# A change to a kernel

A Trainium2 kernel in Tile. Each change is traced through the code before it is run; then its result is given, and at the end why.

## The inputs

From the reference program:

~~~python
D_MODEL = 1024
BATCH = 1
SEQ = 256
DEPTH = 2
N_MIXERS = 2
HEAD_DIM = 64
MIX_WIDTH = D_MODEL
MEM_HEADS = 4
MEM_WIDTH = MEM_HEADS * HEAD_DIM
TOK_WIDTH = MIX_WIDTH - MEM_WIDTH
MEM_LEN = 256
S5_GROUP_CH = 16
S5_GROUPS = TOK_WIDTH // S5_GROUP_CH
S5_STATE = 64
DT_MIN = 0.001
DT_MAX = 0.1
MOBA_HEADS = TOK_WIDTH // HEAD_DIM
MOBA_BLOCK = 256
MOBA_TOPK = 3
Q_CHUNK = 32
FFN_HIDDEN = -(-(8 * D_MODEL) // (3 * 256)) * 256
N_S5_LAYERS = (DEPTH + 1) // 2
N_MOBA_LAYERS = DEPTH // 2
RMS_EPS = 1e-6
NEG_INF = -1e30
kernel_name = "hybrid_s5_moba_memory_trunk"
~~~

The reference program's inputs, by name, type and shape:

~~~text
x: float32 [1, 256, 1024]
mem: float32 [1, 256, 1024]
mem_norm_g: float32 [1024]
w_mem_kv: float32 [1024, 512]
mix_norm_g: float32 [2, 1024]
s5_w_in: float32 [1, 1024, 1024]
s5_lambda_re: float32 [1, 48, 64]
s5_lambda_im: float32 [1, 48, 64]
s5_log_dt: float32 [1, 48]
s5_b_re: float32 [1, 48, 64, 16]
s5_b_im: float32 [1, 48, 64, 16]
s5_c_re: float32 [1, 48, 16, 64]
s5_c_im: float32 [1, 48, 16, 64]
s5_d: float32 [1, 768]
s5_w_glu: float32 [1, 768, 768]
s5_b_glu: float32 [1, 768]
moba_w_in: float32 [1, 1024, 2560]
w_out: float32 [2, 1024, 1024]
ffn_norm_g: float32 [2, 1024]
w_gate: float32 [2, 1024, 2816]
w_up: float32 [2, 1024, 2816]
w_down: float32 [2, 2816, 1024]
final_norm_g: float32 [1024]
~~~

## The kernel

This version passes the check below.

~~~python
import math
from contextlib import ExitStack
import numpy as np
import concourse.bass as bass
import concourse.tile as tile
from concourse import mybir
F32 = mybir.dt.float32
F32R = mybir.dt.float32r
I32 = mybir.dt.int32
AF = mybir.ActivationFunctionType
ALU = mybir.AluOpType
AX = mybir.AxisListType
PSUM = bass.MemoryType.PSUM
P = 128
D = 1024
KT = D // P
T = 256
HID = 2816
FT = HID // P
NPAIR = 24
NG = 48
CH = 4
NCH = T // CH
HEADS = 12
MEMH = 4
EPS = 1e-6
BIG = 1e33
MAGIC = 12582912.0
SLOPES = [float(np.float32(2.0 ** (-8.0 * (n + 1) / HEADS))) for n in range(HEADS)]
C_ID = 0
C_MASK = 128
C_SGN = 130
C_E = 131
C_J = 163
C_N = 227
UNIT = 4
NU = NPAIR // UNIT
G_MEM, G_MIX0, G_MIX1, G_FFN0, G_FFN1, G_FIN = (8 * i for i in range(6))
P_BG = 48
P_D = 54
P_LR = 78
P_LI = 126
P_DT = 174
P_N = 222
def f32(ap):
    return ap.bitcast(F32)
class Trunk:
    def __init__(self, ctx, tc, I, O):
        self.ctx, self.tc, self.nc, self.I, self.O = ctx, tc, tc.nc, I, O
        self.chunks, self.loaded, self.queue = [], [], []
        self.n_load = 0
    def pool(self, ctx, name, bufs=1, **k):
        return ctx.enter_context(self.tc.tile_pool(name=name, bufs=bufs, reuse_waits="tile", **k))
    def rings(self, ctx, nm, raw, hi):
        self.raw, self.whi, self.wlo = (self.pool(ctx, nm + k, n) for k, n in
                                        (("raw", raw), ("hi", hi), ("lo", hi)))
        self.n_raw = raw
    def banks(self, ctx, nm, **banks):
        for k, n in banks.items():
            setattr(self, "ps_" + k, self.pool(ctx, nm + k, n, space=PSUM))
    def bank(self, kind):
        return getattr(self, "ps_" + kind).tile([P, 512], F32, tag=kind, name=kind)
    def plan(self, name, idx, shape, eng="av"):
        self.chunks.append((name, idx, shape, eng))
    def load_w(self, n=1):
        for _ in range(n):
            if self.n_load < self.stop:
                name, idx, (a, b), eng = self.chunks[self.n_load]
                self.n_load += 1
                raw = self.raw.tile([P, a * b], F32, tag="raw", name="raw")
                self.nc.sync.dma_start(out=raw, in_=self.I[name][idx])
                self.loaded.append((raw, b, eng))
    def split_w(self):
        nc = self.nc
        if not self.loaded:
            self.load_w()
        if not self.loaded:
            return
        raw, b, eng = self.loaded.pop(0)
        n = raw.shape[1]
        hi = self.whi.tile([P, n], F32R, tag="whi", name="whi")
        lo = self.wlo.tile([P, n], F32R, tag="wlo", name="wlo")
        if eng[0] == "a":
            nc.scalar.activation(out=hi, in_=raw, func=AF.Copy)
        else:
            nc.gpsimd.tensor_scalar(hi, raw, 1.0, 0.0, op0=ALU.mult, op1=ALU.add)
        e = nc.vector if eng[1] == "v" else nc.gpsimd
        e.tensor_sub(out=lo, in0=raw, in1=f32(hi))
        self.queue.append((hi.rearrange("p (a b) -> p a b", b=b), lo.rearrange("p (a b) -> p a b", b=b)))
        if len(self.loaded) < self.n_raw:
            self.load_w()
    def weights(self, ahead=2):
        while len(self.queue) < 1 + ahead and (self.loaded or self.n_load < self.stop):
            self.split_w()
        hi, lo = self.queue.pop(0)
        return [(hi[:, k], lo[:, k]) for k in range(hi.shape[1])]
    def mm3(self, out, lhs, rhs, first=True, last=True):
        n = len(lhs)
        mm = self.nc.tensor.matmul
        for i, ((ah, al), (bh, bl)) in enumerate(zip(lhs, rhs)):
            mm(out, ah, bh, start=(first and i == 0), stop=False)
            mm(out, ah, bl, start=False, stop=False)
            mm(out, al, bh, start=False, stop=(last and i == n - 1))
    def square(self, sums, x, k):
        nc = self.nc
        if k == 0:
            sums.append(self.tmp.tile([P, T], F32, tag="acc", name="acc"))
            nc.scalar.activation(out=sums[0], in_=x, func=AF.Square)
            return
        s = self.tmp.tile([P, T], F32, tag="sq", name="sq")
        nc.scalar.activation(out=s, in_=x, func=AF.Square)
        if k == KT - 1:
            sums.append(s)
        else:
            nc.gpsimd.tensor_add(out=sums[0], in0=sums[0], in1=s)
    def rstd_col(self, sums, nm):
        nc, v = self.nc, self.nc.vector
        ps = self.bank("pv")
        for h in range(2):
            for i, s in enumerate(sums):
                nc.tensor.matmul(ps[:, h:h + 1], s[:, h * P:(h + 1) * P], self.ones[:, 0:1],
                                 start=(i == 0), stop=(i == len(sums) - 1))
        x = self.small.tile([P, 2], F32, tag="rs_v", name="rs_v")
        y = self.small.tile([P, 2], F32, tag=nm, name=nm)
        w = self.small.tile([P, 2], F32, tag="rs_w", name="rs_w")
        v.tensor_scalar(x, ps[:, 0:2], 1.0 / D, EPS, op0=ALU.mult, op1=ALU.add)
        v.tensor_single_scalar(w.bitcast(I32), x.bitcast(I32), 1, op=ALU.arith_shift_right)
        v.tensor_scalar(y.bitcast(I32), w.bitcast(I32), -1, 1597463007, op0=ALU.mult, op1=ALU.add)
        for it in range(3):
            v.tensor_mul(w, y, y)
            v.scalar_tensor_tensor(w, x, -0.5, w, op0=ALU.mult, op1=ALU.mult)
            v.scalar_tensor_tensor(y, w, 1.5, y, op0=ALU.add, op1=ALU.mult)
        return y
    def rstd_row(self, rcol, nm, n=1, eighth=False):
        nc = self.nc
        d = self.tmp.tile([P, 2, P], F32, tag="diag", name="diag", bufs=1)
        for h in range(2):
            nc.vector.tensor_scalar_mul(d[:, h], self.ident, rcol[:, h:h + 1])
        ps = self.bank("pv")
        nc.tensor.matmul(ps[:, 0:T], self.ones, d.rearrange("p a b -> p (a b)"), start=True, stop=True)
        r = self.act.tile([P, n, T], F32, tag=nm, name=nm)
        for i in range(n):
            nc.scalar.activation(out=r[:, i], in_=ps[:, 0:T], func=AF.Copy)
        if eighth:
            r8 = self.act.tile([P, T], F32, tag=nm + "8", name=nm + "8")
            nc.scalar.activation(out=r8, in_=ps[:, 0:T], func=AF.Copy, scale=0.125)
            return r, r8
        return r
    def scaled(self, x, g, nm):
        nc = self.nc
        h = self.act.tile([P, T], F32R, tag=nm + "h", name=nm + "h")
        l = self.act.tile([P, T], F32R, tag=nm + "l", name=nm + "l")
        nc.scalar.activation(out=h, in_=x, func=AF.Copy, scale=g)
        nc.vector.scalar_tensor_tensor(l, x, g, f32(h), op0=ALU.mult, op1=ALU.subtract)
        return h, l
    def split(self, h, l, x):
        self.nc.scalar.activation(out=h, in_=x, func=AF.Copy)
        self.nc.vector.tensor_sub(out=l, in0=x, in1=f32(h))
    def gcol(self, off, k):
        return self.par[:, off + k:off + k + 1]
    def proj(self, xs, w, ps=None):
        ps = self.bank("mm")[:, :T] if ps is None else ps
        self.mm3(ps, w, xs)
        return ps
    def tok_part(self, ps, xs, part):
        w = self.weights()
        n = len(w)
        for h in range(2):
            t = slice(h * P, (h + 1) * P)
            self.mm3(ps[h], [(a[:, t], b[:, t]) for a, b in xs[part * n:part * n + n]], w, part == 0, part == 1)
    def v_evac(self, ps, rc, dst):
        nc = self.nc
        for h in range(2):
            o = ps[h].rearrange("p (a b) -> p a b", a=4)
            c = rc[:, h:h + 1]
            nc.scalar.activation(out=dst[:, h, :, 0], in_=o, func=AF.Copy, scale=c)
            nc.vector.scalar_tensor_tensor(dst[:, h, :, 1], o, c, f32(dst[:, h, :, 0]),
                                           op0=ALU.mult, op1=ALU.subtract)
    def qk_evac(self, pool, ps, r, nm, bufs, keep=False):
        if keep:
            t = pool.tile([P, T], F32, tag=nm + "f", name=nm + "f", bufs=bufs)
        else:
            t = self.tmp.tile([P, T], F32, tag="ev", name="ev")
        self.nc.vector.tensor_mul(t, ps, r)
        h = pool.tile([P, T], F32R, tag=nm + "h", name=nm + "h", bufs=bufs)
        l = pool.tile([P, T], F32R, tag=nm + "l", name=nm + "l", bufs=bufs)
        self.split(h, l, t)
        return h, l, t
    class Head:
        pass
    def mem_heads(self, out):
        hs = []
        for pr in range(2):
            for e in range(2):
                h = self.Head()
                h.slope, h.q, h.k, h.e = None, self.mq[pr], self.mk[pr], e
                h.vt, h.hd, h.out = self.mv, 2 * pr + e, out[pr]
                hs.append(h)
        return hs
    def moba_heads(self, p, q, k, vt, out):
        hs = []
        for e in range(2):
            h = self.Head()
            h.slope, h.q, h.k, h.e = SLOPES[2 * p + e], q, k, e
            h.vt, h.hd, h.out = vt, (2 * p + e) % 4, out
            hs.append(h)
        return hs
    def alibi(self, h):
        if h is not None and h.slope is not None:
            h.sb = self.ap.tile([P, 384], F32, tag="sb", name="sb", bufs=3)
            self.nc.gpsimd.tensor_scalar(h.sb, self.dist, -h.slope, 1.0, op0=ALU.mult, op1=ALU.mult)
    def lane(self, new, mid, old, kind="sc"):
        nc, v = self.nc, self.nc.vector
        mm = nc.tensor.matmul
        if new is not None:
            h = new
            r = slice(64 * h.e, 64 * h.e + 64)
            qh, ql, qf = h.q
            kh, kl, kf = h.k
            h.s = s = self.bank(kind)
            if h.slope is None:
                h.blocks = [(0, slice(0, T)), (1, slice(T, 2 * T))]
                h.order, h.n0 = [0, 2, 1, 3], 0
                for i, c in h.blocks:
                    t = slice(i * P, (i + 1) * P)
                    self.mm3(s[:, c], [(qh[r, t], ql[r, t])], [(kh[r], kl[r])])
            else:
                h.blocks = [(0, slice(0, P)), (1, slice(P, P + T))]
                h.order, h.n0 = [0, 1, 2], P
                mm(s[:, 0:P], qf[r, 0:P], kf[r, 0:P], start=True, stop=True)
                self.mm3(s[:, P:P + T], [(qh[r, P:T], ql[r, P:T])], [(kh[r], kl[r])])
        if mid is not None:
            h = mid
            n = len(h.order) * P
            tp = self.bank("tp")
            for i, c in enumerate(h.order):
                nc.tensor.transpose(tp[:, i * P:(i + 1) * P], h.p[:, c * P:(c + 1) * P], self.ident)
            h.ph = self.tmp.tile([P, 512], F32R, tag="ph", name="ph")
            h.pl = self.tmp.tile([P, 512], F32R, tag="pl", name="pl")
        if old is not None:
            h = old
            n = len(h.order) * P
            o = self.bank("pv")
            w = [h.vt[:, k, h.hd].rearrange("p a b -> p (a b)") for k in range(2)]
            mm(o[:, 0:T], w[0], h.ph[:, 0:T], start=True, stop=False)
            mm(o[:, 0:T], w[0], h.pl[:, 0:T], start=False, stop=False)
            mm(o[:, h.n0:T], w[1], h.ph[:, T:n], start=False, stop=False)
            mm(o[:, h.n0:T], w[1], h.pl[:, T:n], start=False, stop=True)
        if new is not None:
            h = new
            nm = self.small.tile([P, 2], F32, tag="nm", name="nm")
            if h.slope is None:
                src = h.s
                v.tensor_reduce(nm, src.rearrange("p (a b) -> p a b", a=2), axis=AX.X, op=ALU.max, negate=True)
            else:
                src = h.sb
                mx = self.small.tile([P, 2], F32, tag="mx", name="mx")
                for i, c in h.blocks:
                    v.tensor_tensor_reduce(out=src[:, c], in0=src[:, c], in1=h.s[:, c], scale=1.0, scalar=-3e38,
                                           op0=ALU.add, op1=ALU.max, accum_out=mx[:, i:i + 1])
                v.tensor_scalar_mul(nm, mx, -1.0)
            sm = self.small.tile([P, 2], F32, tag="sm", name="sm")
            h.p = self.tmp.tile([P, 512], F32, tag="p", name="p")
            for i, c in h.blocks:
                nc.scalar.activation(out=h.p[:, c], in_=src[:, c], func=AF.Exp, bias=nm[:, i:i + 1],
                                     accum_out=sm[:, i:i + 1])
        if mid is not None:
            h = mid
            n = len(h.order) * P
            nc.scalar.activation(out=h.ph[:, :n], in_=tp[:, :n], func=AF.Copy)
            v.tensor_sub(out=h.pl[:, :n], in0=tp[:, :n], in1=f32(h.ph[:, :n]))
        if new is not None:
            h = new
            ri = self.small.tile([P, 2], F32, tag="ri", name="ri")
            v.reciprocal(ri, sm)
            for i, c in h.blocks:
                v.tensor_scalar_mul(h.p[:, c], h.p[:, c], ri[:, i:i + 1])
        if old is not None:
            h = old
            r = slice(64 * h.e, 64 * h.e + 64)
            if h.e == 0:
                self.ot = self.tmp.tile([P, T], F32, tag="otile", name="otile")
            t = self.tmp.tile([P, T], F32, tag="ot", name="ot")
            nc.scalar.activation(out=t[r], in_=o[64:128, 0:T], func=AF.Copy)
            v.tensor_add(out=self.ot[r], in0=o[0:64, 0:T], in1=t[r])
            if h.e == 1:
                self.split(*h.out, self.ot)
    def st(self, *shape, keep=False):
        i = self._n = getattr(self, "_n", -1) + 1
        if shape == (5, NG) and not keep:
            self._w = getattr(self, "_w", -1) + 1
            return self.yp.tile([P, 5, NG], F32, name=f"st{i}", tag=f"y{self._w}")
        if not shape and not keep:
            k = self._s = getattr(self, "_s", -1) + 1
            if k < 10:
                if k % 5 == 0:
                    self._t = self.yp.tile([P, 5, NG], F32, name=f"st{i}", tag=f"y{4 + k // 5}")
                return self._t[:, k % 5]
        return self.s5s.tile([P, *(shape or (NG,))], F32, name=f"st{i}", tag=f"st{i}")
    def exp_front(self, x):
        nc, v = self.nc, self.nc.vector
        t, k, r, th = (self.st() for _ in range(4))
        v.tensor_scalar(t, x, 1.4426950408889634, MAGIC, op0=ALU.mult, op1=ALU.add)
        v.tensor_scalar(k, t, MAGIC, -127.0, op0=ALU.subtract, op1=ALU.max)
        v.tensor_scalar_min(k, k, 128.0)
        v.scalar_tensor_tensor(r, k, -0.693145751953125, x, op0=ALU.mult, op1=ALU.add)
        v.scalar_tensor_tensor(r, k, -1.42860682030941723e-06, r, op0=ALU.mult, op1=ALU.add)
        nc.scalar.activation(out=th, in_=r, func=AF.Tanh, scale=0.5)
        v.tensor_scalar(t.bitcast(I32), k, 127.0, 8388608.0, op0=ALU.add, op1=ALU.mult)
        return t, th
    def exp_back(self, t, th):
        v = self.nc.vector
        n, d = self.st(), self.st()
        v.tensor_scalar_add(n, th, 1.0)
        v.tensor_scalar(d, th, -1.0, 1.0, op0=ALU.mult, op1=ALU.add)
        v.reciprocal(d, d)
        v.tensor_mul(n, n, d)
        v.tensor_mul(n, n, t)
        return n
    def s5_coef(self):
        nc, v = self.nc, self.nc.vector
        par, con = self.par, self.con
        lr, li, ldt = par[:, P_LR:P_LR + NG], par[:, P_LI:P_LI + NG], par[:, P_DT:P_DT + NG]
        sgn = con[:, C_SGN:C_SGN + 1]
        self.halfpi, self.nsgn, self.sc2pi = (self.st(1, keep=True) for _ in range(3))
        PR, PI = self.st(5, NG, keep=True), self.st(5, NG, keep=True)
        self.PR, self.PI = PR, PI
        self.WR, self.WI = self.st(CH, NG, keep=True), self.st(CH, NG, keep=True)
        self.m4, self.f4 = self.st(keep=True), self.st(keep=True)
        e1 = self.exp_front(ldt)
        AR, AI = self.st(5, NG), self.st(5, NG)
        w1, w2 = self.st(5, NG), self.st(5, NG)
        v.memset(AR[:, 4], 1.0)
        v.memset(AI[:, 4], 0.0)
        v.memset(self.halfpi, math.pi / 2)
        v.tensor_scalar_mul(self.nsgn, sgn, -1.0)
        v.tensor_scalar_mul(self.sc2pi, sgn, -6.283185)
        yield
        dt = self.exp_back(*e1)
        x, th = self.st(), self.st()
        v.tensor_mul(x, lr, dt)
        v.tensor_mul(th, li, dt)
        e2 = self.exp_front(x)
        t, r, ab, sn, cs = (self.st() for _ in range(5))
        v.tensor_scalar(t, th, 1.0 / (2 * math.pi), MAGIC, op0=ALU.mult, op1=ALU.add)
        v.tensor_scalar_sub(t, t, MAGIC)
        v.scalar_tensor_tensor(r, t, -6.28125, th, op0=ALU.mult, op1=ALU.add)
        v.scalar_tensor_tensor(r, t, -1.9350051879882812e-03, r, op0=ALU.mult, op1=ALU.add)
        v.scalar_tensor_tensor(r, t, -3.01991598196757e-07, r, op0=ALU.mult, op1=ALU.add)
        v.tensor_scalar(r, r, 3.1415925, -3.1415925, op0=ALU.min, op1=ALU.max)
        nc.scalar.activation(out=ab, in_=r, func=AF.Abs)
        nc.scalar.activation(out=sn, in_=r, func=AF.Sin)
        nc.scalar.activation(out=cs, in_=ab, func=AF.Sin, scale=-1.0, bias=self.halfpi)
        v.tensor_scalar_mul(self.f4, r, 2.0 / math.pi)
        yield
        mag = self.exp_back(*e2)
        den, nr, fr, fi, u1, u2 = (self.st() for _ in range(6))
        v.tensor_mul(u1, mag, mag)
        v.tensor_mul(self.m4, u1, u1)
        v.tensor_mul(u1, lr, lr)
        v.tensor_mul(u2, li, li)
        v.tensor_add(den, u1, u2)
        v.reciprocal(den, den)
        v.tensor_mul(AR[:, 3], mag, cs)
        v.tensor_mul(AI[:, 3], mag, sn)
        yield
        def cmul(o, a, b):
            n = o.stop - o.start
            bc = lambda z: z[:, a:a + 1].to_broadcast([P, n, NG])
            p, q = w1[:, 0:n], w2[:, 0:n]
            v.tensor_mul(p, AR[:, b], bc(AR))
            v.tensor_mul(q, AI[:, b], bc(AI))
            v.tensor_sub(AR[:, o], p, q)
            v.tensor_mul(p, AR[:, b], bc(AI))
            v.tensor_mul(q, AI[:, b], bc(AR))
            v.tensor_add(AI[:, o], p, q)
        cmul(slice(2, 3), 3, slice(3, 4))
        cmul(slice(0, 2), 2, slice(2, 4))
        yield
        v.tensor_scalar_add(nr, AR[:, 3], -1.0)
        v.tensor_mul(u1, nr, lr)
        v.tensor_mul(u2, AI[:, 3], li)
        v.tensor_add(u1, u1, u2)
        v.tensor_mul(fr, u1, den)
        v.tensor_mul(u1, AI[:, 3], lr)
        v.tensor_mul(u2, nr, li)
        v.tensor_sub(u1, u1, u2)
        v.tensor_mul(fi, u1, den)
        yield
        bc = lambda a: a[:, None, :].to_broadcast([P, 5, NG])
        v.tensor_mul(w1, AR, bc(fr))
        v.tensor_mul(w2, AI, bc(fi))
        v.tensor_sub(PR, w1, w2)
        v.tensor_mul(w1, AR, bc(fi))
        v.tensor_mul(w2, AI, bc(fr))
        v.tensor_add(w1, w1, w2)
        v.tensor_scalar_mul(PI, w1, sgn)
        yield
        for i in range(CH):
            v.tensor_scalar_mul(self.WR[:, i], AR[:, CH - i], self.nsgn)
            v.tensor_copy(out=self.WI[:, i], in_=AI[:, CH - i])
        yield
    def s5_buffers(self):
        nc = self.nc
        t = lambda nm, n: [self.s5t.tile([P, 512], F32, name=f"{nm}{i}", tag=f"{nm}{i}") for i in range(n)]
        self.tm, self.dec, self.vin = t("tm", 3), t("dec", 2), t("vin", 2)
        gj = lambda a: a.rearrange("p (a b) -> p a b", b=NCH)
        for a in self.tm:
            nc.gpsimd.memset(a, 0.0)
        for a in self.dec + self.vin:
            nc.gpsimd.memset(gj(a)[:, :, 0:1], 0.0)
        self.dm = self.s5s.tile([32, NPAIR, 32], F32, name="dm", tag="dm")
        nc.gpsimd.tensor_mul(self.dm, self.con[0:32, C_E:C_E + 32][:, None, :].to_broadcast([32, NPAIR, 32]),
                             self.par[0:32, P_D:P_D + NPAIR][:, :, None].to_broadcast([32, NPAIR, 32]))
    def s5_load(self, b):
        u = self.unit[b] = self.Head()
        G = slice(2 * UNIT * b, 2 * UNIT * (b + 1))
        u.G = G
        u.b, u.c = [], []
        for i in range(2):
            for nm, l in (("b", u.b), ("c", u.c)):
                t = self.s5t.tile([P, 2 * UNIT, 16], F32, tag=f"{nm}{i}", name=f"{nm}{i}", bufs=2)
                self.nc.sync.dma_start(out=t, in_=self.I[nm][i][:, G])
                l.append(t)
    def new(self, tag, bufs, n=512):
        return self.s5t.tile([P, n], F32, tag=tag, name=tag, bufs=bufs)
    def s5_ab(self, b):
        v, g = self.nc.vector, self.nc.gpsimd
        u, U = self.unit[b], UNIT
        n = U * 5 * 32
        u.AB, m1, m2 = self.new("AB", 2, n), self.new("tA", 1, n), self.new("tB", 1, n)
        at = lambda a, gg: a.rearrange("p (q i g c) -> p q i g c", q=U, i=5, g=2)[:, :, :, gg]
        for gg in range(2):
            co = lambda a: (a[:, :, u.G].rearrange("p i (q g) -> p q i g", g=2)[:, :, :, gg]
                            [:, :, :, None].to_broadcast([P, U, 5, 16]))
            be = lambda a: (a.rearrange("p (q g) c -> p q g c", g=2)[:, :, gg][:, :, None, :]
                            .to_broadcast([P, U, 5, 16]))
            g.tensor_mul(at(m1, gg), be(u.b[0]), co(self.PR))
            v.tensor_mul(at(m2, gg), be(u.b[1]), co(self.PI))
        v.tensor_add(u.AB, m1, m2)
    def s5_wo(self, b):
        v, g, con = self.nc.vector, self.nc.gpsimd, self.con
        u, U = self.unit[b], UNIT
        u.wo, m1, m2 = self.new("wo", 4), self.new("tA", 1), self.new("tB", 1)
        gic = lambda a: a.rearrange("p (a i c) -> p a i c", i=CH, c=16)
        cw = lambda a: a[:, :, u.G].rearrange("p i a -> p a i")[:, :, :, None].to_broadcast([P, 2 * U, CH, 16])
        ce = lambda a: a[:, :, None, :].to_broadcast([P, 2 * U, CH, 16])
        g.tensor_mul(gic(m1), ce(u.c[0]), cw(self.WR))
        v.tensor_mul(gic(m2), ce(u.c[1]), cw(self.WI))
        v.tensor_sub(u.wo, m1, m2)
        u.rc, u.rs = self.new("rc", 4), self.new("rs", 4)
        g.tensor_mul(u.rc.rearrange("p (a b) -> p a b", b=NCH),
                     self.f4[:, u.G][:, :, None].to_broadcast([P, 2 * U, NCH]),
                     con[:, C_J:C_J + NCH][:, None, :].to_broadcast([P, 2 * U, NCH]))
        v.tensor_scalar(u.rs, u.rc, MAGIC, MAGIC, op0=ALU.add, op1=ALU.subtract)
        g.tensor_sub(u.rc, u.rc, u.rs)
    def s5_wp(self, b):
        nc = self.nc
        u, U = self.unit[b], UNIT
        ps = self.bank("tp")
        for q in range(U):
            nc.tensor.transpose(ps[:, q * P:(q + 1) * P], u.AB[:, q * 160:q * 160 + P], self.ident)
        u.wp, u.ws = self.new("wp", 2), self.new("ws", 2)
        nc.scalar.activation(out=u.wp, in_=ps, func=AF.Copy)
        hs = lambda a: a.rearrange("p (q h s) -> p q h s", q=U, h=2)
        for h in range(2):
            nc.scalar.activation(out=hs(u.ws)[:, :, h], in_=hs(ps)[:, :, 1 - h], func=AF.Copy)
    def s5_rot(self, b):
        nc = self.nc
        u = self.unit[b]
        nc.scalar.activation(out=u.rs, in_=u.rc, func=AF.Sin, scale=self.sc2pi)
        nc.scalar.activation(out=u.rc, in_=u.rc, func=AF.Abs)
        nc.scalar.activation(out=u.rc, in_=u.rc, func=AF.Sin, scale=-6.283185, bias=self.halfpi)
        u.dec = self.dec[b % 2]
        nc.scalar.activation(out=u.dec.rearrange("p (a b) -> p a b", b=NCH)[:, :, 1:],
                             in_=self.m4[:, u.G][:, :, None].to_broadcast([P, 2 * UNIT, NCH - 1]), func=AF.Copy)
    def s5_tm(self, b):
        nc, v = self.nc, self.nc.vector
        u, U = self.unit[b], UNIT
        u.wx = self.new("wx", 3)
        for h in range(2):
            nc.sync.dma_start(out=u.wx[64 * h:64 * h + 64], in_=u.wo[64 - 64 * h:128 - 64 * h])
        gic = lambda a: a.rearrange("p (a i c) -> p a i c", i=CH, c=16)
        ps = self.bank("tp")
        for q in range(U):
            nc.tensor.matmul(ps[0:32, q * P:(q + 1) * P], u.AB[:, q * 160 + P:q * 160 + 160],
                             u.wo[:, q * P:(q + 1) * P], start=True, stop=True)
        k0 = gic(ps)[0:32, :, 0]
        v.tensor_add(out=k0, in0=k0, in1=self.dm[:, U * b:U * b + U].rearrange("p q (g c) -> p (q g) c", g=2))
        u.tm = self.tm[b % 3]
        for i in range(CH):
            nc.scalar.activation(out=gic(u.tm)[32 * i:32 * i + 32, :, i:CH], in_=gic(ps)[0:32, :, 0:CH - i],
                                 func=AF.Copy)
    def u_evac(self, c, ps, rc):
        nc, v, con = self.nc, self.nc.vector, self.con
        u64 = self.s5t.tile([64, 8, CH, 32], F32, name="u64", tag="u64")
        for i in range(CH):
            h, o = i // 2, 64 * (i % 2)
            src = ps[h][o:o + 64].rearrange("p (a b) -> p a b", b=32)
            nc.scalar.activation(out=u64[:, :, i], in_=src, func=AF.Copy, scale=rc[o:o + 64, h:h + 1])
        ps = self.bank("tp")
        for q in range(8):
            nc.tensor.transpose(ps[:, q * 64:(q + 1) * 64], u64[:, q].rearrange("p a b -> p (a b)"),
                                self.ident[0:64, 0:64])
        src = ps.rearrange("p (a b) -> p a b", b=64)
        for n in range(2):
            t = self.act.tile([P, UNIT, 2, NCH], F32, name=f"u2_{2 * c + n}", tag=f"gl{2 * c + n}")
            self.u2.append([t[:, q].rearrange("p a b -> p (a b)") for q in range(UNIT)])
            for gg in range(2):
                m = con[:, C_MASK + gg:C_MASK + gg + 1]
                s, dst = src[:, 4 * n:4 * n + 4], t[:, :, gg]
                if gg:
                    nc.scalar.activation(out=dst, in_=s, func=AF.Copy, scale=m)
                else:
                    v.tensor_scalar_mul(dst, s, m)
    def s5_state_mm(self, b):
        u = self.unit[b]
        u.ps = []
        for w in (u.wp, u.ws):
            ps = self.bank("sc")
            for q in range(UNIT):
                self.nc.tensor.matmul(ps[:, q * P:(q + 1) * P], w[:, q * P:(q + 1) * P], self.u2[b][q],
                                      start=True, stop=True)
            u.ps.append(ps)
    def s5_scan(self, b):
        v = self.nc.vector
        u = self.unit[b]
        gj = lambda a: a.rearrange("p (a b) -> p a b", b=NCH)
        m1, m2 = self.vin[b % 2], self.new("B", 1)
        for m, ps, rot in zip((m1, m2), u.ps, (u.rc, u.rs)):
            v.tensor_mul(gj(m)[:, :, 1:], gj(ps)[:, :, :-1], gj(rot)[:, :, 1:])
        v.tensor_add(out=gj(m1)[:, :, 1:], in0=gj(m1)[:, :, 1:], in1=gj(m2)[:, :, 1:])
        u.z = self.new("Z", 2)
        v.tensor_tensor_scan(u.z, u.dec, m1, 0.0, op0=ALU.mult, op1=ALU.add)
    def s5_turn(self, b):
        u = self.unit[b]
        self.nc.gpsimd.tensor_mul(u.rs, u.z, u.rs)
        self.nc.vector.tensor_mul(u.rc, u.z, u.rc)
    def s5_y(self, b):
        nc = self.nc
        u = self.unit[b]
        py = self.bank("sc")
        for q in range(UNIT):
            c = slice(q * P, (q + 1) * P)
            nc.tensor.matmul(py[:, c], self.u2[b][q], u.tm[:, c], start=True, stop=False)
            nc.tensor.matmul(py[:, c], u.rc[:, c], u.wo[:, c], start=False, stop=False)
            nc.tensor.matmul(py[:, c], u.rs[:, c], u.wx[:, c], start=False, stop=True)
        hf = b % 2
        if hf == 0:
            self.yv = self.s5t.tile([P, CH, 8, 16], F32, name="yv", tag="u64")
        src = py.rearrange("p (q g i c) -> p g i q c", q=UNIT, g=2, i=CH)
        for gg in range(2):
            r = slice(64 * gg, 64 * gg + 64)
            dst = self.yv[r, :, UNIT * hf:UNIT * hf + UNIT]
            if gg:
                nc.scalar.activation(out=dst, in_=src[r, gg], func=AF.Copy)
            else:
                nc.vector.tensor_copy(out=dst, in_=src[r, gg])
    def s5_gelu(self, o):
        nc = self.nc
        tp = self.bank("tp")
        for i in range(CH):
            nc.tensor.transpose(tp[:, i * P:(i + 1) * P], self.yv[:, i].rearrange("p a b -> p (a b)"),
                                self.ident)
        src = tp.rearrange("p (i g j) -> p g i j", i=CH, g=2)
        for gg in range(2):
            f = 2 * o + gg
            y = self.yp.tile([P, T], F32, tag=f"y{f}", name=f"y{f}")
            nc.scalar.activation(out=y.rearrange("p (i j) -> p i j", i=CH), in_=src[:, gg], func=AF.Gelu)
            h = self.act.tile([P, T], F32R, tag=f"xg{f}h", name=f"yh{f}")
            l = self.act.tile([P, T], F32R, tag=f"xg{f}l", name=f"yl{f}")
            self.split(h, l, y)
            self.y.append(y)
            self.yhl.append((h, l))
    def glu(self, out):
        nc, v = self.nc, self.nc.vector
        hb = self.small.tile([P, 6], F32, name="hb", tag="hb", bufs=1)
        v.tensor_scalar_mul(hb, self.par[:, P_BG:P_BG + 6], 0.5)
        for f in range(6):
            ps = self.proj(self.yhl, self.weights())
            t = self.tmp.tile([P, T], F32, tag="ev", name="ev")
            nc.scalar.activation(out=t, in_=ps, func=AF.Tanh, scale=0.5, bias=hb[:, f:f + 1])
            w = self.tmp.tile([P, T], F32, tag="ev2", name="ev2")
            v.scalar_tensor_tensor(w, t, 1.0, self.y[f], op0=ALU.add, op1=ALU.mult)
            h, l = out[f]
            nc.scalar.activation(out=h, in_=w, func=AF.Copy, scale=0.5)
            v.scalar_tensor_tensor(l, w, 0.5, f32(h), op0=ALU.mult, op1=ALU.subtract)
    def mixers0(self, memcat):
        nc, v, I = self.nc, self.nc.vector, self.I
        nc.sync.dma_start(out=self.par, in_=I["par"])
        xt = [self.act.tile([P, 2, T], F32, tag=f"gl{i}", name=f"x{i}") for i in range(4)]
        load_x = lambda i: nc.sync.dma_start(out=xt[i], in_=I["x"][:, 2 * i:2 * i + 2])
        load_x(0)
        load_x(1)
        self.load_w()
        nc.sync.dma_start(out=self.con, in_=I["con"])
        load_x(2)
        load_x(3)
        self.load_w(2)
        self.unit = {}
        self.s5_load(0)
        v.memset(self.ones, 1.0)
        x = [xt[k // 2][:, k % 2] for k in range(KT)]
        sums, xs = [], []
        coef = self.s5_coef()
        next(coef)
        for k in range(4):
            xs.append(self.scaled(x[k], self.gcol(G_MIX0, k), f"xg{k}"))
        self.split_w()
        next(coef)
        for k in range(4):
            self.square(sums, x[k], k)
        for k in range(4, KT):
            xs.append(self.scaled(x[k], self.gcol(G_MIX0, k), f"xg{k}"))
        self.split_w()
        for k in range(4, KT):
            self.square(sums, x[k], k)
        next(coef)
        self.s5_buffers()
        self.u2, self.y, self.yhl = [], [], []
        ups = [[self.bank("mm")[:, :T] for _ in range(2)], [self.bank("sc")[:, :T] for _ in range(2)], None]
        self.tok_part(ups[0], xs, 0)
        rc = self.rstd_col(sums, "rc")
        next(coef)
        self.tok_part(ups[0], xs, 1)
        next(coef)
        next(coef)
        self.s5_load(1)
        self.s5_ab(0)
        self.u_evac(0, ups[0], rc)
        next(coef)
        self.tok_part(ups[1], xs, 0)
        r, r8 = self.rstd_row(rc, "rr", 1, True)
        self.s5_wo(0)
        self.tok_part(ups[1], xs, 1)
        self.s5_wp(0)
        self.s5_rot(0)
        ups[2] = [self.bank("mm")[:, :T] for _ in range(2)]
        self.tok_part(ups[2], xs, 0)
        self.s5_load(2)
        self.s5_ab(1)
        self.u_evac(1, ups[1], rc)
        self.s5_tm(0)
        self.tok_part(ups[2], xs, 1)
        self.s5_wo(1)
        self.u_evac(2, ups[2], rc)
        fill = self.fillers0(xs, r8, memcat)
        for s in range(2, NU + 4):
            self.step(s, fill)
        for _ in fill:
            pass
    def step(self, s, fill):
        t1, t2, m1, m2 = s, s - 1, s - 2, s - 3
        ok = lambda b: 0 <= b < NU
        if ok(t1 + 1) and t1 + 1 not in self.unit:
            self.s5_load(t1 + 1)
        if ok(m1):
            self.s5_state_mm(m1)
        if ok(t2):
            self.s5_wp(t2)
        if ok(m2):
            self.s5_turn(m2)
        if ok(t1):
            self.s5_ab(t1)
        if ok(m1):
            self.s5_scan(m1)
        next(fill, None)
        if ok(t2):
            self.s5_rot(t2)
        if ok(m2):
            self.s5_y(m2)
        if ok(t1):
            self.s5_wo(t1)
        if ok(t2):
            self.s5_tm(t2)
        next(fill, None)
        if ok(m2) and m2 % 2:
            self.s5_gelu(m2 // 2)
    def fillers0(self, xs, r8, memcat):
        nc = self.nc
        self.mq = []
        for m in range(2):
            ps = self.proj(xs, self.weights())
            yield
            self.mq.append(self.qk_evac(self.act, ps, r8, "mq", 2))
        ms, sums = [], []
        for i in range(4):
            t = self.tmp.tile([P, 2, T], F32, tag="xin", name="xin")
            nc.sync.dma_start(out=t, in_=self.I["mem"][:, 2 * i:2 * i + 2])
            for j in range(2):
                k = 2 * i + j
                ms.append(self.scaled(t[:, j], self.gcol(G_MEM, k), f"xg{k}"))
                self.square(sums, t[:, j], k)
            if i == 1:
                yield
        rc = self.rstd_col(sums, "rc_mem")
        rr = self.rstd_row(rc, "rr_mem")
        self.mk = []
        for m in range(2):
            ps = self.proj(ms, self.weights())
            yield
            self.mk.append(self.qk_evac(self.act, ps, rr[:, 0], f"mk{m}", 1))
        self.mv = self.act.tile([P, 2, MEMH, 2, 64], F32R, name="mv", tag="mv")
        ps = [self.bank("mm")[:, :T] for _ in range(2)]
        self.tok_part(ps, ms, 0)
        yield
        self.tok_part(ps, ms, 1)
        yield
        self.v_evac(ps, rc, self.mv)
        hs = self.mem_heads(memcat)
        at = lambda i: hs[i] if 0 <= i < len(hs) else None
        for i in range(len(hs) + 2):
            self.lane(at(i), at(i - 1), at(i - 2), "mm")
            yield
    def mixers1(self, pool, xs, rc, r, r8, cat):
        self.ap = pool
        heads, done = [], [0]
        at = lambda i: heads[i] if 0 <= i < len(heads) else None
        def lane(final=False):
            i = done[0]
            if i >= len(heads) + (2 if final else 0):
                return False
            done[0] += 1
            self.alibi(at(i + 1))
            self.lane(at(i), at(i - 1), at(i - 2))
            return True
        self.mq = []
        for m in range(2):
            ps = self.proj(xs, self.weights())
            self.mq.append(self.qk_evac(self.act, ps, r8, "mq", 2))
        heads += self.mem_heads(cat[6:8])
        for grp in range(3):
            vt = pool.tile([P, 2, 4, 2, 64], F32R, tag="vt", name="vt", bufs=2)
            ps = [self.bank("mm")[:, :T] for _ in range(2)]
            for i in range(2):
                self.tok_part(ps, xs, i)
                lane()
            self.v_evac(ps, rc, vt)
            for p in (2 * grp, 2 * grp + 1):
                ps = self.proj(xs, self.weights())
                q = self.qk_evac(pool, ps, r8, "qq", 3, keep=True)
                lane()
                ps = self.proj(xs, self.weights())
                k = self.qk_evac(pool, ps, r[:, 0], "kk", 3, keep=True)
                hs = self.moba_heads(p, q, k, vt, cat[p])
                if done[0] >= len(heads):
                    self.alibi(hs[0])
                heads += hs
                lane()
        return lambda: lane(True)
    def residual(self, ps, k, g, sums, xn=None):
        nc = self.nc
        x = self.x[k]
        if xn is not None:
            a, b = (z.rearrange("p (i j) -> p i j", i=CH) for z in (ps, x))
            nc.vector.tensor_add(out=xn.rearrange("p (j i) -> p i j", i=CH), in0=a, in1=b)
            x = self.x[k] = xn
        else:
            nc.vector.tensor_add(out=x, in0=ps, in1=x)
        h = self.scaled(x, self.gcol(g, k), f"xg{k}") if g is not None else None
        self.square(sums, x, k)
        return h
    def w_out(self, cat, order, g, lane=None):
        sums, xs = [], []
        late = 2
        a, b = order[:-late], order[-late:]
        first = []
        for k in range(3):
            w = self.weights(3 - k)
            ps = self.bank("mm")[:, :T]
            self.mm3(ps, [w[i] for i in a], [cat[i] for i in a], True, False)
            first.append((ps, w))
            if lane is not None:
                lane()
        while lane is not None and lane():
            pass
        for k in range(KT):
            if k < 3:
                ps, w = first[k]
                self.mm3(ps, [w[i] for i in b], [cat[i] for i in b], False, True)
            else:
                w = self.weights()
                ps = self.proj([cat[i] for i in order], [w[i] for i in order])
            xs.append(self.residual(ps, k, g, sums))
        return xs, sums
    def ffn(self, pool, xs, sums, g, xn=None):
        nc, v = self.nc, self.nc.vector
        hid = []
        rr = None
        def finish(f, s, t):
            w = self.tmp.tile([P, T], F32, tag="ev2", name="ev2")
            v.tensor_mul(w, s, t[:, T:2 * T])
            h = pool.tile([P, T], F32R, tag=f"hh{f}", name=f"hh{f}")
            l = pool.tile([P, T], F32R, tag=f"hl{f}", name=f"hl{f}")
            self.split(h, l, w)
            hid.append((h, l))
        late = None
        for f in range(FT):
            ps = self.bank("mm")
            for j in range(2):
                self.mm3(ps[:, j * T:(j + 1) * T], self.weights(), xs)
                if j == 0 and late is not None:
                    finish(*late)
            if rr is None:
                rr = self.rstd_row(self.rstd_col(sums, "rc"), "rr", 2)
            t = self.tmp.tile([P, 512], F32, tag="p", name="gu")
            v.tensor_mul(t, ps, rr.rearrange("p a b -> p (a b)"))
            s = self.tmp.tile([P, T], F32, tag="ev", name="ev")
            nc.scalar.activation(out=s, in_=t[:, 0:T], func=AF.Silu)
            late = (f, s, t)
        sums = []
        out = []
        for m in range(KT):
            ps = self.bank("mm")[:, :T]
            n = 0
            for c in range(3):
                w = self.weights()
                if late is not None:
                    finish(*late)
                    late = None
                self.mm3(ps, w, hid[n:n + len(w)], c == 0, c == 2)
                n += len(w)
            out.append(self.residual(ps, m, g, sums, xn[m] if xn else None))
        return out, sums
    def hl(self, nm, n):
        a = [self.act.tile([P, 2, T], F32R, tag=f"{nm}{i}", name=f"{nm}{i}") for i in range(n)]
        return [(t[:, 0], t[:, 1]) for t in a]
    def run(self):
        nc, tc, ctx = self.nc, self.tc, self.ctx
        full, halfk = (KT, P), (KT // 2, T)
        for i in range(6):
            self.plan("w_u", i, halfk)
        for i in range(2):
            self.plan("w_q0", i, full)
        for i in range(2):
            self.plan("w_mk", i, full)
        for i in range(2):
            self.plan("w_mv", i, halfk)
        for i in range(6):
            self.plan("w_glu", i, (6, P))
        self.stop = len(self.chunks)
        def layer(i):
            for c in range(KT):
                self.plan(f"w_out{i}", c, full)
            for c in range(2 * FT):
                self.plan(f"w_gu{i}", c, full)
            for c in range(KT):
                for j, n in enumerate((8, 7, 7)):
                    self.plan(f"w_down{i}_{j}", c, (n, P))
        layer(0)
        for c in range(2):
            self.plan("w_q1", c, full)
        for c in range(18):
            self.plan("w_qkv1", c, full if c // 2 % 3 else halfk, "ag" if c % 4 == 1 else "av")
        layer(1)
        self.cst, self.act, self.tmp, self.small = (
            self.pool(ctx, n, b) for n, b in (("cst", 1), ("act", 1), ("tmp", 2), ("small", 2)))
        self.par = self.cst.tile([P, P_N], F32, name="par")
        self.con = self.cst.tile([P, C_N], F32, name="con")
        self.ones = self.cst.tile([P, P], F32, name="ones")
        self.ident = self.con[:, C_ID:C_ID + P]
        memcat = self.hl("mcat", 2)
        ctx.enter_context(tc.manual_schedule())
        with ExitStack() as sx:
            self.banks(sx, "a", mm=2, sc=3, tp=2, pv=1)
            with ExitStack() as sy:
                self.s5s = self.pool(sy, "s5s")
                self.s5t = self.pool(sy, "s5t")
                self.yp = self.pool(sy, "yp")
                self.rings(sy, "a", 3, 3)
                self.mixers0(memcat)
                gl = self.hl("gl", 6)
                self.glu(gl)
        self.stop = len(self.chunks)
        with ExitStack() as sx:
            self.banks(sx, "b", mm=3, sc=2, tp=2, pv=1)
            self.rings(sx, "b", 5, 5)
            xp = self.pool(sx, "xp")
            new = lambda nm: [xp.tile([P, T], F32, tag=f"{nm}{k}", name=f"{nm}{k}") for k in range(KT)]
            self.load_w(3)
            self.x = new("xa")
            for k in range(KT):
                nc.sync.dma_start(out=self.x[k], in_=self.I["x"][:, k])
            self.load_w(2)
            xs, sums = self.w_out(gl + memcat, [6, 7, 0, 1, 2, 3, 4, 5], G_FFN0)
            with ExitStack() as sy:
                xs, sums = self.ffn(self.pool(sy, "hid0"), xs, sums, G_MIX1, new("xb"))
            rc = self.rstd_col(sums, "rc")
            r, r8 = self.rstd_row(rc, "rr", 1, True)
            with ExitStack() as sy:
                ap = self.pool(sy, "att")
                self.dist = ap.tile([P, 384], F32, name="dist", tag="dist")
                nc.sync.dma_start(out=self.dist, in_=self.I["dist"])
                cat = self.hl("gl", 6) + self.hl("mcat", 2)
                lane = self.mixers1(ap, xs, rc, r, r8, cat)
                xs, sums = self.w_out(cat, [6, 7, 0, 1, 2, 3, 4, 5], G_FFN1, lane)
            with ExitStack() as sy:
                _, sums = self.ffn(self.pool(sy, "hid1"), xs, sums, None)
            rr = self.rstd_row(self.rstd_col(sums, "rc"), "rr")
            for k in range(KT):
                t = self.tmp.tile([P, T], F32, tag="ev", name="ev")
                nc.vector.scalar_tensor_tensor(t, self.x[k], self.gcol(G_FIN, k), rr[:, 0],
                                               op0=ALU.mult, op1=ALU.mult)
                nc.sync.dma_start(out=self.O["out"][:, k], in_=t)
def trunk(tc, I, O):
    with ExitStack() as ctx:
        Trunk(ctx, tc, I, O).run()
def _consts():
    c = np.zeros((P, C_N), np.float32)
    c[:, C_ID:C_ID + P] = np.eye(P)
    p = np.arange(P)
    for g in range(2):
        c[:, C_MASK + g] = (p // 16) % 2 == g
    c[:, C_SGN] = np.where(p < 64, -1.0, 1.0)
    c[:, C_E:C_E + 32] = (p[:, None] % 16) == (np.arange(32)[None] % 16)
    c[:, C_J:C_J + NCH] = np.arange(NCH)[None]
    q = p[:, None]
    k = np.arange(T)[None]
    d0 = np.where(k[:, :P] <= q, q - k[:, :P], BIG)
    d1 = np.where(k <= q + P, q + P - k, BIG)
    return c, np.concatenate([d0, d1], 1).astype(np.float32)
def _feat_perm():
    o, g, r, c = np.meshgrid(np.arange(3), np.arange(2), np.arange(8), np.arange(16), indexing="ij")
    return (((o * 8 + r) * 2 + g) * 16 + c).reshape(-1)
def _mt(w, per=2):
    K, M = w.shape
    a = w.reshape(K // P, P, M // P // per, per, P).transpose(2, 1, 3, 0, 4)
    return np.ascontiguousarray(a).reshape(M // P // per, P, per * K)
def _mv(w, parts=1):
    K, M = w.shape
    a = w.reshape(parts, K // P // parts, P, M // T, T).transpose(3, 0, 2, 1, 4)
    return np.ascontiguousarray(a).reshape(M // T * parts, P, K // P // parts * T)
def _cols(v):
    return np.ascontiguousarray(v.reshape(-1, P).T)
def layout(inp):
    a = {k: np.asarray(v) for k, v in inp.items()}
    perm = _feat_perm()
    tok = a["x"].shape[1]
    xT = a["x"][0].T.reshape(KT, P, NCH, CH).transpose(1, 0, 3, 2).reshape(P, KT, tok)
    memT = a["mem"][0].T.reshape(KT, P, T).transpose(1, 0, 2)
    con, dist = _consts()
    r = {"con": con, "dist": dist, "x": xT, "mem": memT}
    dup = lambda z: np.concatenate([z, z], 0)
    lr, li = dup(a["s5_lambda_re"][0].T), dup(a["s5_lambda_im"][0].T)
    ldt = np.broadcast_to(a["s5_log_dt"][0][None], (P, NG))
    d = a["s5_d"][0].reshape(NPAIR, 32).T
    r["par"] = np.concatenate(
        [_cols(a["mem_norm_g"]), _cols(a["mix_norm_g"][0]), _cols(a["mix_norm_g"][1]),
         _cols(a["ffn_norm_g"][0]), _cols(a["ffn_norm_g"][1]), _cols(a["final_norm_g"]),
         _cols(a["s5_b_glu"][0][perm]), np.concatenate([d] * 4, 0), lr, li, ldt], 1)
    br, bi = (a[n][0].transpose(1, 0, 2) for n in ("s5_b_re", "s5_b_im"))
    cr, ci = (a[n][0].transpose(2, 0, 1) for n in ("s5_c_re", "s5_c_im"))
    r["b"] = np.stack([np.concatenate([br, bi], 0), np.concatenate([bi, br], 0)])
    r["c"] = np.stack([np.concatenate([cr, ci], 0), np.concatenate([ci, cr], 0)])
    w = a["s5_w_in"][0]
    r["w_u"] = _mv(w[:, :768], 2)
    r["w_q0"] = _mt(w[:, 768:], 1)
    kv = a["w_mem_kv"]
    r["w_mk"] = _mt(kv[:, :256], 1)
    r["w_mv"] = _mv(kv[:, 256:], 2)
    r["w_glu"] = _mt(a["s5_w_glu"][0][perm][:, perm], 1)
    r["w_out0"] = _mt(np.concatenate([a["w_out"][0][:768][perm], a["w_out"][0][768:]], 0), 1)
    r["w_out1"] = _mt(a["w_out"][1], 1)
    w = a["moba_w_in"][0]
    r["w_q1"] = _mt(w[:, 2304:], 1)
    qkv = []
    for g in range(3):
        qkv += list(_mv(w[:, 1536 + g * 256:1536 + (g + 1) * 256], 2))
        for p in (2 * g, 2 * g + 1):
            qkv += [_mt(w[:, o + p * P:o + (p + 1) * P], 1)[0] for o in (0, 768)]
    r["w_qkv1"] = np.stack(qkv)
    for i in range(2):
        gu = np.stack([a["w_gate"][i].reshape(D, FT, P), a["w_up"][i].reshape(D, FT, P)], 2).reshape(D, 2 * HID)
        r[f"w_gu{i}"] = _mt(gu, 1)
        wd = _mt(a["w_down"][i], 1).reshape(KT, P, FT, P)
        for j, (lo, hi) in enumerate(((0, 8), (8, 15), (15, 22))):
            r[f"w_down{i}_{j}"] = wd[:, :, lo:hi].reshape(KT, P, (hi - lo) * P)
    return {k: np.ascontiguousarray(v) for k, v in r.items()}
def kernel(**inputs):
    import concourse.bacc as _bacc
    from concourse.bass_utils import run_bass_kernel_spmd as _run
    nc = _bacc.Bacc("TRN2", target_bir_lowering=False, num_devices=1)
    arrays = layout(inputs)
    I = {n: nc.dram_tensor(f"in_{n}", z.shape, mybir.dt.from_np(z.dtype), kind="ExternalInput").ap()
         for n, z in arrays.items()}
    O = {"out": nc.dram_tensor("out_0", (P, KT, T), F32, kind="ExternalOutput").ap()}
    with tile.TileContext(nc) as tc:
        trunk(tc, I, O)
    r = _run(nc, [{f"in_{n}": z for n, z in arrays.items()}], core_ids=[0])
    out = r.results[0]["out_0"]
    return np.ascontiguousarray(out.transpose(2, 1, 0)).reshape(1, T, D)
~~~

## The check

Each version is built for the chip and then run in the instruction-level simulator with its race detector on. The run must end, and the outputs must be finite and agree with the reference within bounds. A version can fail by a data race, a semaphore race, a deadlock, NaN or inf, wrong values, a read of memory that it has not written, or a refusal by the build. The simulator fills memory that was never written with NaN and refuses most reads of bytes that still belong to an earlier tile. Tile gives a tile its slot at its first write; tiles of one tag take their slots in the order in which the code first writes them, while other ready work may be reordered; a deadlock over slots is found when the kernel is built.

## Change 1, to the kernel above

~~~diff
--- before.py
+++ after.py
@@ -47,13 +47,14 @@
 class Trunk:
     def __init__(self, ctx, tc, I, O):
         self.ctx, self.tc, self.nc, self.I, self.O = ctx, tc, tc.nc, I, O
-        self.chunks, self.loaded, self.queue = [], [], []
+        self.chunks, self.loaded, self.half, self.queue = [], [], [], []
         self.n_load = 0
     def pool(self, ctx, name, bufs=1, **k):
         return ctx.enter_context(self.tc.tile_pool(name=name, bufs=bufs, reuse_waits="tile", **k))
-    def rings(self, ctx, nm, raw, hi):
+    def rings(self, ctx, nm, raw, hi, lo, ahead):
+        self.ahead = ahead
         self.raw, self.whi, self.wlo = (self.pool(ctx, nm + k, n) for k, n in
-                                        (("raw", raw), ("hi", hi), ("lo", hi)))
+                                        (("raw", raw), ("hi", hi), ("lo", lo)))
         self.n_raw = raw
     def banks(self, ctx, nm, **banks):
         for k, n in banks.items():
@@ -70,28 +71,38 @@
                 raw = self.raw.tile([P, a * b], F32, tag="raw", name="raw")
                 self.nc.sync.dma_start(out=raw, in_=self.I[name][idx])
                 self.loaded.append((raw, b, eng))
-    def split_w(self):
+    def split_hi(self):
         nc = self.nc
         if not self.loaded:
             self.load_w()
         if not self.loaded:
             return
         raw, b, eng = self.loaded.pop(0)
-        n = raw.shape[1]
-        hi = self.whi.tile([P, n], F32R, tag="whi", name="whi")
-        lo = self.wlo.tile([P, n], F32R, tag="wlo", name="wlo")
+        hi = self.whi.tile([P, raw.shape[1]], F32R, tag="whi", name="whi")
         if eng[0] == "a":
             nc.scalar.activation(out=hi, in_=raw, func=AF.Copy)
         else:
             nc.gpsimd.tensor_scalar(hi, raw, 1.0, 0.0, op0=ALU.mult, op1=ALU.add)
-        e = nc.vector if eng[1] == "v" else nc.gpsimd
+        self.half.append((raw, hi, b, eng))
+    def split_lo(self):
+        if not self.half:
+            self.split_hi()
+        if not self.half:
+            return
+        raw, hi, b, eng = self.half.pop(0)
+        lo = self.wlo.tile([P, raw.shape[1]], F32R, tag="wlo", name="wlo")
+        e = self.nc.vector if eng[1] == "v" else self.nc.gpsimd
         e.tensor_sub(out=lo, in0=raw, in1=f32(hi))
         self.queue.append((hi.rearrange("p (a b) -> p a b", b=b), lo.rearrange("p (a b) -> p a b", b=b)))
-        if len(self.loaded) < self.n_raw:
+        if len(self.loaded) + len(self.half) < self.n_raw:
             self.load_w()
-    def weights(self, ahead=2):
-        while len(self.queue) < 1 + ahead and (self.loaded or self.n_load < self.stop):
-            self.split_w()
+    def weights(self, ahead=None):
+        ahead = self.ahead if ahead is None else ahead
+        more = lambda: self.loaded or self.n_load < self.stop
+        while len(self.queue) < 1 + ahead and (self.half or more()):
+            self.split_lo()
+        while len(self.queue) + len(self.half) < 2 + ahead and more():
+            self.split_hi()
         hi, lo = self.queue.pop(0)
         return [(hi[:, k], lo[:, k]) for k in range(hi.shape[1])]
     def mm3(self, out, lhs, rhs, first=True, last=True):
@@ -606,13 +617,13 @@
         next(coef)
         for k in range(4):
             xs.append(self.scaled(x[k], self.gcol(G_MIX0, k), f"xg{k}"))
-        self.split_w()
+        self.split_lo()
         next(coef)
         for k in range(4):
             self.square(sums, x[k], k)
         for k in range(4, KT):
             xs.append(self.scaled(x[k], self.gcol(G_MIX0, k), f"xg{k}"))
-        self.split_w()
+        self.split_lo()
         for k in range(4, KT):
             self.square(sums, x[k], k)
         next(coef)
@@ -766,7 +777,7 @@
         a, b = order[:-late], order[-late:]
         first = []
         for k in range(3):
-            w = self.weights(3 - k)
+            w = self.weights(2)
             ps = self.bank("mm")[:, :T]
             self.mm3(ps, [w[i] for i in a], [cat[i] for i in a], True, False)
             first.append((ps, w))
@@ -867,14 +878,14 @@
                 self.s5s = self.pool(sy, "s5s")
                 self.s5t = self.pool(sy, "s5t")
                 self.yp = self.pool(sy, "yp")
-                self.rings(sy, "a", 3, 3)
+                self.rings(sy, "a", 3, 3, 2, 1)
                 self.mixers0(memcat)
                 gl = self.hl("gl", 6)
                 self.glu(gl)
         self.stop = len(self.chunks)
         with ExitStack() as sx:
             self.banks(sx, "b", mm=3, sc=2, tp=2, pv=1)
-            self.rings(sx, "b", 5, 5)
+            self.rings(sx, "b", 5, 5, 4, 2)
             xp = self.pool(sx, "xp")
             new = lambda nm: [xp.tile([P, T], F32, tag=f"{nm}{k}", name=f"{nm}{k}") for k in range(KT)]
             self.load_w(3)
~~~

### Trace

1. The diff, hunk by hunk.
- `__init__` adds the list `self.half`.
- `rings` takes separate `hi` and `lo` buffer counts and stores `self.ahead`.
- `split_w` becomes `split_hi` (tag `whi`; ACT or GpSimd) and `split_lo` (tag `wlo`; Vector or GpSimd). A raw tile whose hi half alone is done sits in `half`.
- The reload test counts `loaded` plus `half`.
- `weights` fills `queue` to 1+ahead, then `queue` plus `half` to 2+ahead, then pops.
- `mixers0` calls `split_lo` twice where `split_w` stood.
- `w_out` calls `weights(2)` where it called `weights(3 - k)`.
- Ring a becomes raw 3, hi 3, lo 2, ahead 1. Ring b becomes raw 5, hi 5, lo 4, ahead 2.

2. `half` and the names. Are all names defined before their first read? `self.half` is set in `__init__`, and `self.ahead` in `rings`, which runs before `mixers0` and before `w_out`. No `split_w` call is left: both in `mixers0` are replaced. `split_lo` writes `lo` from `raw` and `f32(hi)`, where `hi` was written by `split_hi` before the append. Engines and dtypes of both instructions are as before. SBUF use shrinks, since each lo ring loses a slot. Nothing here.

3. The raw ring. Can a load want a slot whose reader is emitted later? The entries holding raw tiles are those in `loaded` and `half`. `split_lo` pops one, emits its `tensor_sub` (the last reader), and then loads only if `loaded` plus `half` is below `n_raw`. In ring a: 3 loaded; `split_lo` leaves 2, so a load makes 3, and its slot is the one just read by the emitted sub. `split_hi` only moves an entry from `loaded` to `half`. If `loaded` is empty it loads one more, but then the total is at most `half` plus one, which is below 3. The raw ring is sound.

4. Ring a, hi 3 and lo 2, ahead 1. After two `split_lo` calls `queue` holds 0 and 1. First `tok_part`: `queue` is 2, not below 2; `queue` plus `half` is 2, below 3, so hi2 is written. Pop 0. Live hi: 0, 1, 2 (three). Live lo: 0, 1 (two).

Second call: `split_lo` writes lo2 into lo0's slot, then hi3 goes into hi0's slot. Are the readers of chunk 0 already emitted? `tok_part` runs both `mm3` calls directly after `weights()` and returns, so yes. Those matmuls need `xs`, `w` and a bank, all produced by earlier instructions. The same holds for `proj(xs, self.weights())` in `fillers0` and in `glu`: each consumes its chunk fully before the next call.

Last trip: 18 chunks are planned up to `self.stop` (6+2+2+2+6) and 18 are popped. With `more()` false, the first loop still drains `half` because its condition includes `self.half`. Queue and half end empty. Ring a closes on the consume-before-next-call shape.

5. Ring b in `ffn`, ahead 2. Steady state at a call: queue 2, half 1, the previous chunk fully consumed. `split_lo` makes lo number 3 live (plus the previous, 4 of 4), `split_hi` brings hi to 4 live (plus the previous, 5 of 5). `self.mm3(ps[...], self.weights(), xs)` consumes at once. In the down loop `finish(*late)` sits between `weights()` and `mm3`. The sub emitted by that `weights()` may wait at most for the previous chunk's matmuls, which are already emitted and do not need `finish` of this `late`. Those were the last gate/up matmuls, so this closes too.

6. `w_out`. Here three chunks are held: `first.append((ps, w))`, with the `b` part run later by `self.mm3(ps, [w[i] for i in b], ..., False, True)` in the second loop. How many tiles are wanted while the three are held?

The old call `weights(3 - k)` asked for ahead 3, 2, 1, so from an empty queue four tiles were made at k=0 and none at k=1 or k=2, within 5 slots. Now for layer 0, from an empty queue:
- k=0: lo0, lo1, lo2, then hi3; pop 0; queue {1,2}, half {3}. lo 3 of 4, hi 4 of 5.
- k=1: lo3 and hi4; pop 1; queue {2,3}, half {4}. lo 4 of 4, hi 5 of 5.
- k=2: queue is 2, below 3, so `split_lo` writes lo4, the fifth lo with four slots; then `split_hi` writes hi5, the sixth hi with five slots.

lo4 needs lo0's slot and hi5 needs hi0's. The last readers of both are chunk 0's `b` matmuls, emitted only in the second loop, after k=2. So a first write is placed before the release it depends on.

7. Does that close a cycle in layer 0? `b` is `order[-2:]`, that is `cat[4]` and `cat[5]`, which `glu` wrote before. The PE can run chunk 2's `a` part (lo2, hi2 exist) and then chunk 0's `b` part with nothing from Vector or ACT after lo4 and hi5. If the builder lets other engines go on while Vector waits, this trip resolves; if it takes the slots strictly in code order, it already stops here. The printed lines do not show which.

8. Layer 1, where `lane` is passed. On entry, after the `weights()` calls of `mixers1`, queue is 2 and half is 1. k=0: one lo, one hi; k=1: one lo, one hi, giving lo 4 of 4 and hi 5 of 5 with chunks 0 and 1 held. k=2: again one lo and one hi too many, waiting for chunk 0's `b` matmuls.

What do those need? `cat[4]` and `cat[5]`. Count the lanes. In `mixers1` group 0 runs lanes 0 to 5. Group 1 runs 6 and 7, skips one call (8 heads known), then 8, 9, 10. Group 2 runs 11, skips two, then 12, 13, 14. So `done[0]` is 15 with 16 heads. In `w_out`, lane 15 follows k=0, lane 16 follows k=1, lane 17 follows k=2.

Heads 14 and 15 belong to p=5 and write `cat[5]`. That `self.split(*h.out, self.ot)` runs when head 15 is `old`, in lane 17, which is after `weights(2)` at k=2.

9. The cycle. Weights of `w_out1` carry the default "av", so lo's sub is on Vector and hi's copy on ACT. In code order Vector has: k=2's `tensor_sub` into `wlo`, then lane 17's `tensor_add` into `self.ot` and the `tensor_sub` of `split`. ACT has: k=2's copy into `whi`, then lane 17's copies.
- The `wlo` sub waits for chunk 0's `b` matmuls to release the slot.
- Those matmuls wait for `cat[5]`.
- `cat[5]` waits for lane 17's Vector and ACT work, queued behind the `wlo` and `whi` writes.

The PSUM page of the Trainium skill states that ScalarE and VectorE queues are strict FIFO, so work behind a blocked instruction does not pass it. `ctx.enter_context(tc.manual_schedule())` is in force, so the code's order is the likely queue order. Only a builder that moved lane 17's work ahead on both engines would escape.

10. Weighing. Rings a and `ffn` hold; names, engines and raw loads hold. The fault is the k=2 `weights(2)`: it needs a fifth lo slot of four and a sixth hi slot of five while chunks 0 to 2 are held, and in layer 1 their release depends on work queued behind the request. Wrong data is not expected, since a slot is not given before its release. The expectation is a slot deadlock, found at the build.

Verdict before the run: it deadlocks (chance of passing: 6 in 100).

### Result

The version deadlocked.

~~~text
DeadlockException: Deadlock detected!
Tile whi_5916 (needed by I-5917, InstActivation from kernel.py::83) is waiting for a slot of tag 'whi' (without tag= or offset=, a tile's tag is its name) of pool 'bhi' (bufs=5); all of that tag's slots are held by whi_5588, whi_5664, whi_5737, whi_5813, whi_5874.
Tile wlo_5912 (needed by I-5913, InstTensorTensor from kernel.py::95) is waiting for a slot of tag 'wlo' (without tag= or offset=, a tile's tag is its name) of pool 'blo' (bufs=4); all of that tag's slots are held by wlo_5660, wlo_5733, wlo_5809, wlo_5870.
Tile raw_5914 (needed by I-5915, InstDMACopy from kernel.py::72) is waiting for a slot of tag 'raw' (without tag= or offset=, a tile's tag is its name) of pool 'braw' (bufs=5); all of that tag's slots are held by raw_5586, raw_5662, raw_5735, raw_5811, raw_5872.
If the tiles on a line above must be live at the same time, raise bufs= for their tag or give some of them another tag.
  line 998, in kernel: with tile.TileContext(nc) as tc:
~~~

## Trying a fix

Steps 8 and 9 found it. At layer 1's k=2, `wlo_5912` is a fifth lo against `bufs=4` and `whi_5916` a sixth hi against `bufs=5`; `raw_5914` waits behind I-5913's read. The look-ahead must shrink by one per held chunk.

~~~diff
--- before.py
+++ after.py
@@ -778,5 +778,5 @@
         first = []
         for k in range(3):
-            w = self.weights(2)
+            w = self.weights(3 - k)
             ps = self.bank("mm")[:, :T]
             self.mm3(ps, [w[i] for i in a], [cat[i] for i in a], True, False)
~~~

Held chunks plus `queue` now stay at 4 lo tiles and, with `half`, 5 hi tiles at k=0, 1 and 2, so lo4 and hi5 are first written after chunk 0's `b` matmuls are emitted. The fill at k=0 exactly uses both rings; the slots it reuses belong to a consumed chunk. Ring sizes and SBUF are unchanged. The remaining risk is a race or later slot fault hidden by the stopped build. Chance of passing: 92 in 100.

The patched version passed the check.

The run confirms that the build no longer deadlocks and that the whole version passes; it was not run on a chip. The patch cures the fault. It restores the old argument at one call, so `weights` writes no new tiles at k=1 and k=2, and it gives up the change's constant look-ahead there. The split into `split_hi` and `split_lo` and the smaller lo rings stay. The code shows no other place to mend.

## Why change 1 failed

A slot returns only after its tile's last access, here a read, so under `manual_schedule` a first write that waits for that slot must not stand ahead of work that this access needs on the same engine. The PSUM page of the Trainium skill gives the strict FIFO; `manual_schedule` makes code order the likely queue order. Before the change, `weights(3 - k)` made four tiles of each kind at most, held and queued together, and each ring had five slots.

On a chip. The build stops while the instructions are being ordered, so no program exists and nothing reaches a chip.

The trace in hindsight. The forecast was right, and by the true cause. Step 6 found the shortage of slots; steps 8 and 9 decided the case, and their counts hold on a recount. Step 7 left open whether layer 0 already stops; the tile ids point to layer 1, so in layer 0 the wait likely resolved. Step 9 left open whether lane 17's work is moved ahead; the message shows no such escape. The patched version passed with the ring sizes of the change, which agrees with steps 4 and 5.

To carry over. When a change adds prefetch or removes ring slots, count live tiles at every place that holds a chunk past the next fetch. Where the ring is then too small, check whether what releases the oldest one needs that fetch itself or work queued behind it on the same engine.
